# A change to a kernel

A Trainium2 kernel in Tile. Each change is traced through the code before it is run; then its result is given, and at the end why.

## The inputs

From the reference program:

~~~python
D_MODEL = 1024
BATCH = 1
SEQ = 2048
DEPTH = 1
HEAD_DIM = 64
SWA_Q_HEADS = 8
SWA_KV_HEADS = 2
SWA_GROUP = SWA_Q_HEADS // SWA_KV_HEADS
SWA_WINDOW = 128
SB_HEADS = 8
BLOCK = 128
N_EXPERTS = 32
N_GROUPS = 8
EXPERTS_PER_GROUP = N_EXPERTS // N_GROUPS
TOP_K = 2
D_EXPERT = 512
MOE_BLOCK = 128
LN_EPS = 1e-5
DEEPNORM_ALPHA = (2 * DEPTH) ** 0.25
DEEPNORM_BETA = (8 * DEPTH) ** -0.25
PROJ_SIZES = (SWA_Q_HEADS * HEAD_DIM, SWA_KV_HEADS * HEAD_DIM, SWA_KV_HEADS * HEAD_DIM,
              SB_HEADS * HEAD_DIM, SB_HEADS * HEAD_DIM, SB_HEADS * HEAD_DIM,
              D_MODEL, D_MODEL)
VALUE_SLOTS = (2, 5)
kernel_name = "hybrid_swa_stickbreak_groupmoe_deepnorm"
_drawn_inputs = setup_inputs
def setup_inputs(seed: int = 0) -> dict:
    key = jax.random.key(seed)
    ks = jax.random.split(key, 16)
    n_in = sum(PROJ_SIZES)
    col_scale = jnp.concatenate([
        jnp.full((n,), DEEPNORM_BETA if i in VALUE_SLOTS else 1.0, jnp.float32)
        for i, n in enumerate(PROJ_SIZES)])
    d_a = SWA_Q_HEADS * HEAD_DIM
    d_b = SB_HEADS * HEAD_DIM
    nrm = lambda k, shape: jax.random.normal(k, shape, jnp.float32)
    return {
        "x": nrm(ks[0], (BATCH, SEQ, D_MODEL)),
        "w_in": nrm(ks[1], (DEPTH, D_MODEL, n_in)) * (D_MODEL ** -0.5) * col_scale,
        "b_in": 0.02 * nrm(ks[2], (DEPTH, n_in)),
        "attn_sinks": nrm(ks[3], (DEPTH, SWA_Q_HEADS)),
        "w_branch_a": nrm(ks[4], (DEPTH, d_a, D_MODEL)) * (d_a ** -0.5) * DEEPNORM_BETA,
        "w_branch_b": nrm(ks[5], (DEPTH, d_b, D_MODEL)) * (d_b ** -0.5) * DEEPNORM_BETA,
        "w_out": nrm(ks[6], (DEPTH, D_MODEL, D_MODEL)) * (D_MODEL ** -0.5) * DEEPNORM_BETA,
        "ln1_g": 1.0 + 0.02 * nrm(ks[7], (DEPTH, D_MODEL)),
        "ln1_b": 0.02 * nrm(ks[8], (DEPTH, D_MODEL)),
        "w_router": nrm(ks[9], (D_MODEL, N_EXPERTS)) * (D_MODEL ** -0.5),
        "router_bias": 0.01 * nrm(ks[10], (N_EXPERTS,)),
        "w_gate": nrm(ks[11], (DEPTH, N_EXPERTS, D_MODEL, D_EXPERT)) * (D_MODEL ** -0.5),
        "w_up": nrm(ks[12], (DEPTH, N_EXPERTS, D_MODEL, D_EXPERT)) * (D_MODEL ** -0.5) * DEEPNORM_BETA,
        "w_down": nrm(ks[13], (DEPTH, N_EXPERTS, D_EXPERT, D_MODEL)) * (D_EXPERT ** -0.5) * DEEPNORM_BETA,
        "ln2_g": 1.0 + 0.02 * nrm(ks[14], (DEPTH, D_MODEL)),
        "ln2_b": 0.02 * nrm(ks[15], (DEPTH, D_MODEL)),
    }
def setup_inputs(seed=0):
    import zlib
    import numpy as np
    out = dict(_drawn_inputs(seed))
    spreads = {}
    factors = {'b_in': 4.62, 'attn_sinks': 5.38, 'ln2_g': 2.873, 'ln2_b': 2.865}
    for name, (base, spread) in spreads.items():
        noise = np.random.default_rng([zlib.crc32(name.encode()), seed]).standard_normal(out[name].shape)
        drawn = base * np.exp(spread * noise) if base else spread * noise
        out[name] = __import__('jax').numpy.asarray(drawn.astype(out[name].dtype))
    for name, factor in factors.items():
        out[name] = (out[name] * factor).astype(out[name].dtype)
    return out
~~~

## The kernel

This version passes the check below. Parts that the changes do not touch are left out, as marked.

~~~python
import bisect
from contextlib import ExitStack
import numpy as np
import concourse.bass as bass
from concourse.bass import ds
import concourse.tile as tile
from concourse import mybir
from concourse._compat import with_exitstack
F32 = mybir.dt.float32
F32R = mybir.dt.float32r
BF16 = mybir.dt.bfloat16
I32 = mybir.dt.int32
AF = mybir.ActivationFunctionType
OP = mybir.AluOpType
AX = mybir.AxisListType
PSUM = bass.MemoryType.PSUM
T = 2048
D = 1024
KD = 8
HD = 64
HALF = 1024
BLK = 128
NEG = -1.0e30
ROWS = T + 128
CAPB = 192
GRP = (0, 6, 1, 5, 2, 3, 4, 7)
WIDE = (4, 3, 2, 2, 2, 1, 0, 0)
MIX = {4: (0, 1, 2, 3), 3: (0, 3, 1, 2), 2: (0, 2, 1, 3), 1: (1, 0, 2, 3), 0: (0, 1, 2, 3)}
SLOT = [4 * p + r for p in GRP for r in MIX[WIDE[p]]]
BIG = [r < WIDE[p] for p in GRP for r in MIX[WIDE[p]]]
DONE = (1, 3, 5, 7, 9, 11, 14, 16)
NOV = 32
TROW = 33 * ROWS // 128
SYNC = mybir.DependencyInfo(mybir.DependencyClass.Sync, mybir.DependencyReason.DATA)
NOSYNC = mybir.DependencyInfo(mybir.DependencyClass.NoSync, mybir.DependencyReason.DATA)
NPACE = 32 * 48
LEAD = 12.5
LEAD_END = -4.0
ALPHA = 2.0 ** 0.25
EPS = 1e-5
class Layer:
    def __init__(self, ctx, tc, io, scr):
        self.ctx, self.tc, self.nc = ctx, tc, tc.nc
        self.io, self.scr = io, scr
        self.sb = ctx.enter_context(tc.tile_pool(name="sb", bufs=1))
        self.ps = ctx.enter_context(tc.tile_pool(name="ps", bufs=1, space=PSUM))
        self.n = 0
        self.work, self.mark_w, self.mark_i = 0.0, [], []
    BUFS = {"X": 8, "V": 5, "A": 2, "R": 2, "F": 5, "G": 4, "H": 6, "Y": 2, "C": 2, "Z": 3, "B": 4}
    WORDS = {"X": 2048, "V": 2048, "A": 2048, "R": 2056, "F": 1024, "G": 512, "H": 512, "Y": 1024, "C": 256,
             "Z": 1024, "B": 128}
    def t(self, tag, shape, dt=F32, name=None):
        self.n += 1
        w = int(np.prod(shape[1:]))
        assert w <= self.WORDS[tag], (tag, shape)
        return self.sb.tile(shape, dt, name=f"{name or tag}_{self.n}", tag=tag, bufs=self.BUFS[tag])
    def p(self, tag, shape, dt=F32):
        self.n += 1
        return self.ps.tile(shape, dt, name=f"p{tag}_{self.n}", tag=tag, bufs=2)
    def c(self, name, shape, dt=F32, tag=None):
        return self.sb.tile(shape, dt, name=name, tag=tag or name, bufs=1)
    def split(self, src, hi, lo, lo_eng=None):
        nc = self.nc
        nc.scalar.activation(hi, src, AF.Copy)
        (lo_eng or nc.vector).tensor_tensor(lo, src, hi, op=OP.subtract)
    def consts(self):
        nc, io = self.nc, self.io
        ji = self.ji = self.c("ji", [128, 128], I32)
        nc.gpsimd.iota(ji, pattern=[[1, 128]], base=0, channel_multiplier=-1)
        self.ident = self.c("ident", [128, 128])
        nc.vector.tensor_scalar(self.ident, ji, 0.0, None, op0=OP.is_equal)
# ... lines 72 to 74 left out
        nc.vector.tensor_scalar(self.negmask, ji, 0.0, NEG, op0=OP.is_ge, op1=OP.mult)
        self.binT = self.c("binT", [128, 29])
        nc.sync.dma_start(self.binT, io["binT"])
        self.sinks = self.c("sinks", [128, 8])
    def late_consts(self):
        nc, io = self.nc, self.io
        self.bv = self.t("R", [128, 640], F32, "bv")
        nc.sync.dma_start(self.bv, io["bv"].to_broadcast([128, 640]))
        nc.sync.dma_start(self.sinks, io["sinks"].to_broadcast([128, 8]))
        self.ab = self.t("R", [128, 8, 256], F32, "ab")
        nc.sync.dma_start(self.ab, io["alibi"])
    def first_loads(self, j):
        nc = self.nc
        src = self.io["xT"].rearrange("(k p) t -> p k t", p=128)
        wh = self.t("F", [128, KD, 128], F32R, "wh")
        wl = self.t("F", [128, KD, 128], F32R, "wl")
        hi = [self.t("X", [128, 4, 512], F32R, "xh") for _ in range(2)]
        lo = [self.t("X", [128, 4, 512], F32R, "xl") for _ in range(2)]
        for k in range(KD):
            if k % 4 == 0:
                st = self.t("Z", [128, 4, 128], F32, "ws")
                nc.sync.dma_start(st, self.io["w_in"][j][:, k:k + 4])
                self.split(st, wh[:, k:k + 4], wl[:, k:k + 4])
            st = self.t("H", [128, 512], F32, "xs")
# ... lines 99 to 102 left out
    def load_x(self, c):
        nc = self.nc
        hi, lo = [], []
        for q in range(2):
            hi.append(self.t("X", [128, 4, 512], F32R, "xh"))
            lo.append(self.t("X", [128, 4, 512], F32R, "xl"))
        src = self.io["xT"].rearrange("(k p) t -> p k t", p=128)
        for k in range(0, KD, 2):
            st = self.t("Z", [128, 2, 512], F32, "xs")
# ... lines 112 to 115 left out
    def load_w(self, j, tag="F"):
        nc = self.nc
        st = self.t("Z", [128, KD, 128], F32, "ws")
        nc.sync.dma_start(st, self.io["w_in"][j])
        if tag == "F":
            wh = self.t("F", [128, KD, 128], F32R, "wh")
            wl = self.t("F", [128, KD, 128], F32R, "wl")
        else:
            w = self.t(tag, [128, 2, KD, 128], F32R, "w")
            wh, wl = w[:, 0], w[:, 1]
        self.split(st, wh, wl)
        return wh, wl
    def proj(self, ps, w, x, pace=None):
        nc = self.nc
        ins = []
        (wh, wl), (xh, xl) = w, x
        for k in range(KD):
            h, l = xh[k // 4][:, k % 4, :], xl[k // 4][:, k % 4, :]
            ins.append(nc.tensor.matmul(ps, wh[:, k, :], h, start=k == 0, stop=False))
            ins.append(nc.tensor.matmul(ps, wh[:, k, :], l, start=False, stop=False))
            ins.append(nc.tensor.matmul(ps, wl[:, k, :], h, start=False, stop=k == KD - 1))
        if pace is not None:
            for i, q in enumerate(ins):
                f = (pace + i) / NPACE
                at = f * self.work - LEAD + (LEAD - LEAD_END) * f ** 20
                j = bisect.bisect_right(self.mark_w, at) - 1
                if j >= 0:
                    self.tc.add_manual_dep(q.ins, self.mark_i[j].ins.name, NOSYNC, reason="order")
    def qk_tile(self, j, c, x, w):
        nc = self.nc
        ps = self.p("mm", [128, 512])
        self.proj(ps, w, x)
        hi = self.t("G", [128, 512], F32R, "qkh")
        lo = self.t("G", [128, 512], F32R, "qkl")
        b = self.binT[:, j:j + 1]
        nc.scalar.activation(hi, ps, AF.Identity, bias=b)
        nc.vector.scalar_tensor_tensor(lo, ps, b, hi, op0=OP.add, op1=OP.subtract)
        cs = slice(c * 512, (c + 1) * 512)
        nc.sync.dma_start(self.scr["qkh"][j * 128:(j + 1) * 128, cs], hi.bitcast(F32))
        nc.sync.dma_start(self.scr["qkl"][j * 128:(j + 1) * 128, cs], lo.bitcast(F32))
    def v_weights(self, g):
        nc = self.nc
        wv = self.io["w_v"]
        his, los = [], []
        for k0 in (0, 4):
# ... lines 161 to 189 left out
    def load_k(self, row, k0, k1):
        nc = self.nc
        kt = self.t("V", [128, k1 - k0], F32R, "kt")
        nc.sync.dma_start(kt[0:64, :].bitcast(F32), self.scr["qkh"][row:row + 64, k0:k1])
        nc.sync.dma_start(kt[64:128, :].bitcast(F32), self.scr["qkl"][row:row + 64, k0:k1])
        return kt
    def load_v(self, hd, b0, b1):
        vt = self.t("V", [128, b1 - b0, 128], F32R, "vt")
        self.nc.sync.dma_start(vt.bitcast(F32), self.scr["v"][hd, :, b0:b1, :])
        return vt
    def load_q(self, row, q0, q1):
        nc = self.nc
        qt = self.t("V", [128, 2, q1 - q0], F32R, "qt")
        for s, nm in ((0, "qkh"), (1, "qkl")):
            for r in range(2):
                nc.sync.dma_start(qt[r * 64:(r + 1) * 64, s, :].bitcast(F32), self.scr[nm][row:row + 64, q0:q1])
        return qt
    def score(self, z, qt, q0, kt, k0, n, last=True):
        nc = self.nc
        nc.tensor.matmul(z, qt[:, 0, q0:q0 + 128], kt[:, k0:k0 + n], start=True, stop=False)
        return nc.tensor.matmul(z, qt[:, 1, q0:q0 + 128], kt[:, k0:k0 + n], start=False, stop=last)
    def swa(self, half, g, pr):
        nc = self.nc
        b0 = half * 8
# ... lines 214 to 219 left out
        for i in range(8):
# ... lines 221 to 230 left out
            st = self.sb.tile([128, 6, 2], F32, name=f"st{self.n}", tag="st", bufs=4)
# ... lines 232 to 262 left out
    def combine(self, y, o):
        nc = self.nc
        t = self.t("C", [64, 2, 128], F32, "oc")
        nc.scalar.activation(t, o[64:128], AF.Copy)
        return nc.vector.tensor_tensor(y, o[0:64], t, op=OP.add)
    def sb_head(self, half, h):
        nc = self.nc
        b0 = half * 8
# ... lines 271 to 275 left out
        for pj in range(4):
# ... lines 277 to 282 left out
            for c in range(top, -1, -1):
                at = self.t("A", [128, 2, 4, 2, 128], F32R, "at")
                nbs = [min(4, nk - 4 * c) for nk in nks]
                for a in range(2):
# ... lines 287 to 290 left out
                    k0 = c * 512
                    wz = max(w, 256)
                    diag = c == top
                    z = self.p("z", [128, wz])
                    i = self.score(z, qt, (2 * pj + a) * 128, kt, k0, wz, last=not diag)
                    self.work += 2 * max(wz, 256) / 512 * 0.216 + nb * (0.107 + 0.109)
                    self.mark_w.append(self.work)
                    self.mark_i.append(i)
                    if diag:
                        nc.tensor.matmul(z[:, w - 128:w], self.identb, self.negmask, start=False, stop=True)
# ... lines 301 to 304 left out
                    if diag:
                        nc.gpsimd.memset(kp[:, k0 + w:k0 + w + 1], 1.0)
                    init = 1.0 if diag else kp[:, k0 + w:k0 + w + 1]
                    nc.vector.tensor_tensor_scan(kp[:, k0:k0 + w][:, ::-1], z[:, :w][:, ::-1], s[:, :w], init,
                                                 op0=OP.mult, op1=OP.bypass)
                    nc.gpsimd.tensor_tensor(s[:, :w], s[:, :w], kp[:, k0 + 1:k0 + w + 1], op=OP.mult)
                    aT = self.p("aT", [128, nb, 128])
                    for i in range(nb):
                        nc.tensor.transpose(aT[:, i, :], s[:, i * 128:(i + 1) * 128], self.ident)
                    self.split(aT, at[:, 0, :nb, a, :], at[:, 1, :nb, a, :])
                if nbs[0] < nbs[1]:
                    for r in range(2):
                        nc.gpsimd.memset(at[:, r, nbs[1] - 1, 0, :].bitcast(F32), 0.0)
                for i in range(nbs[1] - 1, -1, -1):
                    for r in range(2):
                        nc.tensor.matmul(o, vt[:, 4 * c + i, :], at[:, r, i], start=(c == top and i == nbs[1] - 1 and r == 0),
                                         stop=(c == 0 and i == 0 and r == 1))
            self.combine(ys[:, 2 * (pj % 2):2 * (pj % 2) + 2, :], o)
            if pj % 2 == 1:
                c = half * 2 + pj // 2
                nc.sync.dma_start(self.scr["yT"][512 + h * 64:512 + (h + 1) * 64, c * 512:(c + 1) * 512],
                                  ys.rearrange("p b q -> p (b q)"))
    def gate_tile(self, j, c, x, pace, w):
        nc = self.nc
        ps = self.p("mm", [128, 512])
        self.proj(ps, w, x, pace)
        sg = self.t("G", [128, 512], F32, "sg")
        nc.scalar.activation(sg, ps, AF.Sigmoid, bias=self.binT[:, 13 + j:14 + j])
        nc.sync.dma_start(self.scr["gate"][j * 128:(j + 1) * 128, c * 512:(c + 1) * 512], sg)
    def gates(self, xs, w):
        ws = {(0, 0): w}
        seq = []
        for h in range(2):
            for j in range(0, 16, 2):
                a, b = [(h, j, 0), (h, j, 1)], [(h, j + 1, 0), (h, j + 1, 1)]
                seq += [a[0], b[0], a[1], b[1]] if (h, j) in ((0, 14), (1, 0)) else a + b
        for i, (h, j, ci) in enumerate(seq):
            if (h, j) not in ws:
                ws[h, j] = self.load_w(13 + j)
            self.gate_tile(j, 2 - 2 * h + ci, xs[ci], i * 24, ws[h, j])
            if h == 0 and not any(q[0] == 0 and q[2] == ci for q in seq[i + 1:]):
                xs[ci] = self.load_x(ci)
    def small(self, shape, dt=F32):
        self.n += 1
        return self.sb.tile(shape, dt, name=f"sm_{self.n}", tag="sm" + str(int(np.prod(shape[1:]))),
                            bufs=4 if np.prod(shape[1:]) < 16 else 2 if np.prod(shape[1:]) < 64 else 1)
    def b(self, shape, dt=F32):
        return self.t("B", shape, dt)
    def norm_consts(self, i):
        nc = self.nc
        gb = self.t("V" if i == 1 else "R", [128, 2, D], F32, "gb")
        nc.sync.dma_start(gb[:, 0, :], self.io[f"ln{i}_g"].to_broadcast([128, D]))
        nc.sync.dma_start(gb[:, 1, :], self.io[f"ln{i}_b"].to_broadcast([128, D]))
        return gb
    def rstd(self, var, n=1):
        v = self.nc.vector
        q = (self.small if n < 3 else self.b)([128, 5, n])
        x, hx, w, y = (q[:, i] for i in range(4))
        v.tensor_scalar(x, var, EPS, None, op0=OP.add)
        v.tensor_scalar(y.bitcast(I32), x.bitcast(I32), 1, None, op0=OP.logical_shift_right)
        v.tensor_scalar(hx, var, EPS, 0.5, op0=OP.add, op1=OP.mult)
        v.tensor_scalar(y.bitcast(I32), y.bitcast(I32), -1.0, float(0x5f3759df), op0=OP.mult, op1=OP.add)
        for i in range(3):
            if n == 1:
                v.scalar_tensor_tensor(w, y, hx, y, op0=OP.mult, op1=OP.mult)
            else:
                v.tensor_tensor(w, y, y, op=OP.mult)
                v.tensor_tensor(w, w, hx, op=OP.mult)
            v.scalar_tensor_tensor(y, w, 1.5, y, op0=OP.subtract, op1=OP.mult, reverse0=True)
        return y
    def moments(self, st):
        mv = self.small([128, 2])
        self.nc.vector.bn_aggr(mv, st)
        return mv[:, 0:1], mv[:, 1:2]
    def tail_setup(self):
        nc = self.nc
        io = self.io
# ... lines 382 to 393 left out
        self.rb = self.c("rb", [128, 32])
        nc.sync.dma_start(self.rb, io["rbias"].to_broadcast([128, 32]))
        self.io8 = self.c("io8", [128, 8])
        nc.gpsimd.iota(self.io8, pattern=[[1, 8]], base=-8, channel_multiplier=0, allow_small_or_imprecise_dtypes=True)
        self.tri = self.c("tri", [128, 128], BF16, "negmask")
        nc.vector.tensor_scalar(self.tri, self.ji, 0.0, None, op0=OP.is_gt)
        self.ones = self.c("ones", [128, 128], BF16, "identb")
        nc.vector.memset(self.ones, 1.0)
        self.run = self.c("run", [128, 32], BF16)
        nc.vector.memset(self.run, 0.0)
        self.tok = self.c("tok", [128, 16, 2], I32)
        nc.gpsimd.memset(self.tok, 0)
        nc.gpsimd.iota(self.tok[:, :, 0], pattern=[[128, 16]], base=0, channel_multiplier=1)
        self.irow = self.c("irow", [128, 32])
        nc.gpsimd.iota(self.irow, pattern=[[1, 32]], base=1, channel_multiplier=0, allow_small_or_imprecise_dtypes=True)
        self.icol = self.c("icol", [32, 1])
        nc.gpsimd.iota(self.icol, pattern=[[0, 1]], base=0, channel_multiplier=1, allow_small_or_imprecise_dtypes=True)
        self.lt = self.c("lt", [32, 32])
        nc.vector.tensor_scalar(self.lt, self.ji[0:32, 0:32], 0.0, None, op0=OP.is_lt)
        self.gc = self.c("gc", [128, 96])
        nc.sync.dma_start(self.gc, io["groups"].to_broadcast([128, 96]))
        self.ogs = self.c("ogs", [128, 16, 8], BF16)
        self.grk = self.c("grk", [128, 16], F32, "sinks")
        self.scats = []
        pi = self.t("H", [128, 256], I32, "padi")
        nc.gpsimd.iota(pi, pattern=[[1, 256]], base=0, channel_multiplier=TROW)
        nc.vector.tensor_scalar(pi, pi, 127, None, op0=OP.bitwise_and)
        pad = self.t("H", [128, 256, 2], I32, "pad")
        nc.vector.memset(pad, 0)
        nc.vector.tensor_scalar(pad[:, :, 0], pi, float(T), None, op0=OP.add)
        tv = self.scr["tab"].rearrange("(p r) v -> p r v", r=TROW)
        for i in range(0, TROW, 256):
            n = min(256, TROW - i)
            nc.sync.dma_start(tv[:, i:i + n, :], pad[:, :n, :])
        zz = self.t("Z", [128, D], F32, "zero")
        nc.vector.memset(zz, 0.0)
        nc.sync.dma_start(self.scr["x1"][T:T + 128], zz)
        nc.sync.dma_start(self.scr["y"][T:T + 128], zz)
    def out_weights(self):
        nc = self.nc
        self.woh, self.wol = [], []
        src = self.io["w_out"].rearrange("(k p) n -> p k n", p=128)
        for k0 in range(0, KD, 2):
            wh = self.t("X", [128, 2, D], F32R, "woh")
            wl = self.t("X", [128, 2, D], F32R, "wol")
            for k in range(2):
                st = self.t("Z", [128, D], F32, "wos")
                nc.sync.dma_start(st, src[:, k0 + k, :])
                self.split(st, wh[:, k, :], wl[:, k, :])
            self.woh.append(wh)
            self.wol.append(wl)
    def tail_chunk(self, c):
        nc = self.nc
        cs = slice(c * 512, (c + 1) * 512)
        yh, yl = [], []
        for q in range(2):
            hi = self.t("V", [128, 4, 512], F32R, "yh")
            lo = self.t("V", [128, 4, 512], F32R, "yl")
            m = 1 if c else 2
            for k in range(0, 4, m):
                st = self.t("H" if m == 1 else "Z", [128, m, 512], F32, "yst")
                r = (q * 4 + k) * 128
                nc.sync.dma_start(st, self.scr["yT"][r:r + m * 128, cs].rearrange("(k p) t -> p k t", p=128))
                self.split(st, hi[:, k:k + m, :], lo[:, k:k + m, :])
            yh.append(hi)
            yl.append(lo)
        if c == 0:
            self.out_weights()
        mh = [self.t("A", [128, 4, 512], F32R, "mh") for _ in range(2)]
        ml = [self.t("R", [128, 4, 512], F32R, "ml") for _ in range(2)]
        for n in range(8):
# ... lines 465 to 470 left out
            for q in range(2):
# ... lines 472 to 477 left out
                r = (q * 8 + n) * 128
                nc.sync.dma_start(g, self.scr["gate"][r:r + 128, cs])
                nc.vector.tensor_tensor(g, ps, g, op=OP.mult)
                ms.append(g)
            nc.gpsimd.tensor_tensor(ms[0], ms[0], ms[1], op=OP.add)
            self.split(ms[0], mh[n // 4][:, n % 4, :], ml[n // 4][:, n % 4, :])
        def rows(g0, g1):
            aff = self.t("C", [128, g1 - g0, 32])
            for tb in range(g0, g1):
                self.tail_rows(c, tb, mh, ml, aff[:, tb - g0, :])
            return g0, g1, aff
        def route(g0, g1, aff):
            nc.scalar.activation(aff, aff, AF.Sigmoid)
            self.route(c * 4 + g0, g1 - g0, aff, c == 3 and g1 == 4)
        if c < 3:
            route(*rows(0, 4))
        else:
            for g in ((0, 1), (1, 3), (3, 4)):
                route(*rows(*g))
    def tail_rows(self, c, tb, mh, ml, aff):
        nc = self.nc
        rows = slice(c * 512 + tb * 128, c * 512 + (tb + 1) * 128)
        z = self.t("Z", [128, D], F32, "z")
        nc.sync.dma_start(z, self.io["x"][rows])
        st = self.small([128, 2, 6])
        ts = slice(tb * 128, (tb + 1) * 128)
# ... lines 504 to 515 left out
        for nh in range(2):
            ns = slice(nh * 512, (nh + 1) * 512)
            nc.vector.scalar_tensor_tensor(z[:, ns], z[:, ns], mean, self.gb[:, 0, ns], op0=OP.subtract, op1=OP.mult)
        lg = self.logits(z, "mm" if c == 3 else "o")
        r = self.rstd(var)
        for h, q in ((0, self.bwr), (32, aff)):
            nc.vector.scalar_tensor_tensor(aff, lg[:, h:h + 32], r, q, op0=OP.mult, op1=OP.add)
        if c == 3:
            nc.scalar.activation(z, z, AF.Copy, scale=r)
            nc.gpsimd.tensor_tensor(z, z, self.gb[:, 1], op=OP.add)
        else:
            for nh in range(2):
                ns = slice(nh * 512, (nh + 1) * 512)
                nc.vector.scalar_tensor_tensor(z[:, ns], z[:, ns], r, self.gb[:, 1, ns], op0=OP.mult, op1=OP.add)
        nc.sync.dma_start(self.scr["x1"][rows], z)
        nc.scalar.activation(z, z, AF.Copy, scale=ALPHA)
        nc.sync.dma_start(self.scr["y"][rows], z)
    def logits(self, z, tag):
        nc = self.nc
# ... lines 535 to 548 left out
        return lg
    def route(self, b0, n, aff, last):
        nc = self.nc
        v = nc.vector
# ... lines 553 to 556 left out
        cmp = self.t("H", [128, m, 4, 4], F32, "cmp")
        nc.gpsimd.memset(cmp.rearrange("p m i j -> p m (i j)")[:, :, ::5], 0.0)
        for i in range(4):
            if i:
# ... lines 561 to 565 left out
        v.tensor_reduce(cnt, cmp, axis=AX.X, op=OP.add)
# ... lines 567 to 593 left out
        v.tensor_reduce(sm, ex, axis=AX.X, op=OP.add)
# ... lines 595 to 605 left out
        v.scalar_tensor_tensor(dst, i2, float(ROWS), r2, op0=OP.mult, op1=OP.add)
# ... lines 607 to 668 left out
        inc, exc, base = (k[:, 2].rearrange("p (i g) -> p i g", g=8)[:, i] for i in range(3))
# ... lines 670 to 677 left out
        v.tensor_reduce(rank, m, axis=AX.X, op=OP.add)
        v.tensor_tensor(o, self.gc[:, 72:80, None].to_broadcast(sh), rank[:, None, :].to_broadcast(sh), op=OP.is_equal)
        v.tensor_tensor(m, o, tok[:, None, :].to_broadcast(sh), op=OP.mult)
        v.tensor_reduce(cnt, m, axis=AX.X, op=OP.add)
# ... lines 682 to 706 left out
    def overflow_list(self):
        nc = self.nc
        v = nc.vector
        w = self.b([32, 3, 32])
        n, inc, exc = (w[:, i] for i in range(3))
        x = self.b([32, 4, 32])
        a, m, b, junk = (x[:, i] for i in range(4))
        ni = self.t("C", [32, 32], I32)
        cap = self.gc[0:32, 32:64]
        v.tensor_tensor(a, self.srt[:, 1], cap, op=OP.subtract)
        v.tensor_scalar(a, a, 0.0, 127.0, op0=OP.max, op1=OP.add)
        v.tensor_copy(ni, a)
        v.tensor_scalar(ni, ni, 7, None, op0=OP.logical_shift_right)
        v.tensor_copy(n, ni)
        v.tensor_tensor_scan(inc, n, n, 0.0, op0=OP.add, op1=OP.bypass)
        v.tensor_tensor(exc, inc, n, op=OP.subtract)
        self.ovn = self.c("ovn", [1, 2], I32)
        v.tensor_copy(self.ovn[:, 0:1], inc[0:1, 31:32])
        v.tensor_tensor(self.late[:, 1:2], self.late[:, 0:1], inc[0:1, 31:32], op=OP.add)
        v.tensor_scalar(self.ovn[:, 1:2], self.late[:, 1:2], 1.0, 16.0, op0=OP.min, op1=OP.mult)
        v.tensor_scalar(m, exc, self.icol, None, op0=OP.is_le)
        v.scalar_tensor_tensor(m, inc, self.icol, m, op0=OP.is_gt, op1=OP.mult)
        v.scalar_tensor_tensor(b, exc, -128.0, cap, op0=OP.mult, op1=OP.add)
        r = self.small([32, 6])
        v.scalar_tensor_tensor(junk, m, 1.0, self.srt[:, 0], op0=OP.mult, op1=OP.mult, accum_out=r[:, 0:1])
        v.scalar_tensor_tensor(junk, m, 1.0, b, op0=OP.mult, op1=OP.mult, accum_out=r[:, 1:2])
        v.scalar_tensor_tensor(r[:, 2:3], self.icol, 128.0, r[:, 1:2], op0=OP.mult, op1=OP.add)
        v.tensor_scalar(r[:, 3:4], r[:, 0:1], 1.0, float(ROWS), op0=OP.add, op1=OP.mult)
        v.tensor_tensor(r[:, 4:5], r[:, 2:3], r[:, 3:4], op=OP.add)
        v.tensor_scalar(r[:, 5:6], r[:, 4:5], float(33 * ROWS - 128), None, op0=OP.min)
        po = self.p("o", [1, 2, 32])
        nc.tensor.matmul(po[:, 0], r[:, 0:1], self.ident[0:32, 0:32], start=True, stop=True)
        nc.tensor.matmul(po[:, 1], r[:, 5:6], self.ident[0:32, 0:32], start=True, stop=True)
        self.ove = self.c("ove", [1, 2, NOV], I32)
        v.tensor_copy(self.ove, po)
    def prep(self, e, row, big):
        nc = self.nc
        S = {"e": e, "w": []}
        tb = [self.sb.tile([q, 2], I32, name=f"tb{self.n}_{q}", tag="tb", bufs=8) for q in (128, 64)[:1 + big]]
        self.n += 1
        S["read"] = nc.sync.dma_start(tb[0], self.scr["tab"][ds(row, 128)])
        if big:
            S["read"] = nc.sync.dma_start(tb[1], self.scr["tab"][ds(row + 128, 64)])
        S["tb"] = tb
        xr = []
        for i, q in enumerate((128, 64)[:len(tb)]):
            xg = self.t("Z", [q, D], F32, "xg")
            S["gather"] = nc.gpsimd.indirect_dma_start(
                out=xg, out_offset=None, in_=self.scr["x1"],
                in_offset=bass.IndirectOffsetOnAxis(ap=tb[i][:, 0:1], axis=0))
            xr.append(xg)
        xt = self.t("A", [128, 2, KD, 128], F32R, "xt")
        for q in range(2):
            pt = self.p("aT", [128, 4, 128])
            for k in range(4):
                nc.tensor.transpose(pt[:, k, :], xr[0][:, (q * 4 + k) * 128:(q * 4 + k + 1) * 128], self.ident)
            self.split(pt, xt[:, 0, q * 4:(q + 1) * 4, :], xt[:, 1, q * 4:(q + 1) * 4, :])
        S["xt"] = xt
        if big:
            x3 = self.x3s[:, self.turn % 2]
            self.turn += 1
            pt = self.p("aT", [128, KD, 64])
            for k in range(KD):
                nc.tensor.transpose(pt[:, k, :], xr[1][:, k * 128:(k + 1) * 128], self.ident[0:64, 0:64])
            self.split(pt, x3[:, :, 0, :], x3[:, :, 1, :])
            S["x3"] = x3
        return S
    def weights(self, name, e, i, lo_eng=None, after=None, sync=True):
        nc = self.nc
        st = self.t("V", [128, 2048], F32, "ws")
        d = nc.sync.dma_start(st, self.io[name][ds(e, 1), :, i * 2048:(i + 1) * 2048].rearrange("o p n -> p (o n)"))
        if after is not None:
            self.tc.add_manual_dep(d.ins, after.ins.name, SYNC if sync else NOSYNC, reason="order")
        wh = self.t("X", [128, 2, 2, 512], F32R, "wh")
        wl = self.t("X", [128, 2, 2, 512], F32R, "wl")
        self.split(st, wh.rearrange("p a b n -> p (a b n)"), wl.rearrange("p a b n -> p (a b n)"), lo_eng)
        return wh, wl
    def gate_up(self, S):
        nc = self.nc
        big = "x3" in S
        ps = [self.p("mm", [128, 512]) for _ in range(2)]
        p3 = [self.p("z", [128, 512]) for _ in range(2)] if big else None
        for c in range(4):
            wh, wl = S["w"][c] if c < len(S["w"]) else self.weights("w_gu", S["e"], c)
            for kk in range(2):
                k = 2 * c + kk
                a, z = k == 0, k == KD - 1
                xh, xl = S["xt"][:, 0, k, :], S["xt"][:, 1, k, :]
                for u in range(2):
                    nc.tensor.matmul(ps[u], xh, wh[:, kk, u, :], start=a, stop=False)
                for u in range(2):
                    nc.tensor.matmul(ps[u], xl, wh[:, kk, u, :], start=False, stop=False)
                if big:
                    x3 = S["x3"][:, k].rearrange("p a b -> p (a b)")
                    for u in range(2):
                        nc.tensor.matmul(p3[u], x3, wh[:, kk, u, :], start=a, stop=False)
                    for u in range(2):
                        nc.tensor.matmul(p3[u], x3, wl[:, kk, u, :], start=False, stop=z)
                for u in range(2):
                    nc.tensor.matmul(ps[u], xh, wl[:, kk, u, :], start=False, stop=z)
        S["ps"], S["p3"] = ps, p3
    def hidden(self, S):
        nc = self.nc
        h = self.t("H", [128, 512], F32, "h")
        nc.scalar.activation(h, S["ps"][0], AF.Silu)
        nc.vector.tensor_tensor(h, h, S["ps"][1], op=OP.mult)
        if S["p3"]:
            gu = []
            for u in range(2):
                t = self.t("H", [64, 512], F32, "gu")
                nc.scalar.activation(t, S["p3"][u][64:128], AF.Copy)
                nc.vector.tensor_tensor(t, S["p3"][u][0:64], t, op=OP.add)
                gu.append(t)
            nc.scalar.activation(gu[0], gu[0], AF.Silu)
            nc.vector.scalar_tensor_tensor(gu[0], gu[0], S["tb"][1][:, 1:2].bitcast(F32), gu[1], op0=OP.mult, op1=OP.mult)
        ht = self.t("F", [128, 2, 4, 128], F32R, "ht")
        pt = self.p("aT", [128, 4, 128])
        for k in range(4):
            nc.tensor.transpose(pt[:, k, :], h[:, k * 128:(k + 1) * 128], self.ident)
        self.split(pt, ht[:, 0], ht[:, 1])
        S["ht"] = ht
        if S["p3"]:
            h3 = self.t("G", [128, 4, 2, 64], F32R, "h3")
            pt = self.p("aT", [128, 4, 64])
            for k in range(4):
                nc.tensor.transpose(pt[:, k, :], gu[0][:, k * 128:(k + 1) * 128], self.ident[0:64, 0:64])
            self.split(pt, h3[:, :, 0, :], h3[:, :, 1, :])
            S["h3"] = h3
    def down(self, S):
        nc = self.nc
        big = "h3" in S
        ws = [self.weights("w_dn", S["e"], c) for c in range(2)]
        g = S["tb"][0][:, 1:2].bitcast(F32)
        y = self.t("F", [128, D], F32, "y")
        y3 = self.t("Y", [64, D], F32, "y3") if big else None
        for nh in range(2):
            ns = slice(nh * 512, (nh + 1) * 512)
            po = self.p("o", [128, 512])
            for f in range(4):
                wh, wl = (w[:, f % 2, nh, :] for w in ws[f // 2])
                nc.tensor.matmul(po, S["ht"][:, 0, f, :], wh, start=f == 0, stop=False)
                nc.tensor.matmul(po, S["ht"][:, 1, f, :], wh, start=False, stop=False)
                nc.tensor.matmul(po, S["ht"][:, 0, f, :], wl, start=False, stop=f == 3)
            nc.scalar.activation(y[:, ns], po, AF.Copy, scale=g)
            if big:
                p3 = self.p("o", [128, 512])
                for f in range(4):
                    wh, wl = (w[:, f % 2, nh, :] for w in ws[f // 2])
                    h3 = S["h3"][:, f].rearrange("p a b -> p (a b)")
                    nc.tensor.matmul(p3, h3, wh, start=f == 0, stop=False)
                    nc.tensor.matmul(p3, h3, wl, start=False, stop=f == 3)
                nc.scalar.activation(y3[:, ns], p3[64:128], AF.Copy)
                nc.vector.tensor_tensor(y3[:, ns], p3[0:64], y3[:, ns], op=OP.add)
        for t, yy in zip(S["tb"], (y, y3)):
            nc.gpsimd.indirect_dma_start(out=self.scr["y"], out_offset=bass.IndirectOffsetOnAxis(ap=t[:, 0:1], axis=0),
                                         in_=yy, in_offset=None, compute_op=OP.add)
    def fence(self, i):
        m = self.nc.gpsimd.memset(self.small([128, 1]), 0.0)
        self.tc.add_manual_dep(m.ins, i.ins.name, NOSYNC, reason="order")
        return m
    def experts(self):
        nc = self.nc
        def expert(i):
            return nc.sync.value_load(self.eid[0:1, i:i + 1], min_val=0, max_val=31)
        def start(i, e=None):
            e = expert(i) if e is None else e
            return self.prep(e, e * ROWS + ROWS, BIG[i])
        self.gb = self.norm_consts(2)
        self.x3s, self.turn = self.t("R", [128, 2, KD, 2, 64], F32R, "x3"), 0
        e = expert(0)
        w = [self.weights("w_gu", e, 0, after=self.fence(self.scats[-1]))]
        cur, nxt, old = start(0, e), start(1), None
        w.append(self.weights("w_gu", e, 1, after=nxt["read"], sync=False))
        w.append(self.weights("w_gu", e, 2, after=self.fence(nxt["gather"])))
        cur["w"] = w
        when = {}
        for q, (b0, b1) in enumerate(zip((0,) + DONE, DONE)):
            for b in range(b0, b1):
                when.setdefault(4 * q + 5 + 2 * (b - b0) if q < 6 else 4 * q + 5 + b - b0, []).append(b)
        for i in range(32):
            if i:
                nxt = start(i + 1) if i < 31 else None
            rows = [self.norm_load(b) for b in when.get(i, ())]
            self.gate_up(cur)
            self.hidden(cur)
            for r in rows:
                self.norm_rows(r, "D")
            if old is not None:
                self.down(old)
            old, cur = cur, nxt
            if i == 1:
                self.token_list()
            if i == 8:
                self.overflow_list()
        self.down(old)
        rows = [self.norm_load(b) for b in (14, 15)]
        for r, how in zip(rows, "DA"):
            self.norm_rows(r, how)
    def norm_load(self, b):
        z = self.t("Y", [128, D], F32, "fz")
        at = bass.IndirectOffsetOnAxis(ap=self.lst[:, b, 0:1], axis=0)
        self.nc.gpsimd.indirect_dma_start(out=z, out_offset=None, in_=self.scr["y"], in_offset=at)
        return z, at
    def norm_rows(self, r, how):
        z, at = r
        self.norm(z, how)
        self.nc.gpsimd.indirect_dma_start(out=self.io["out"], out_offset=at, in_=z, in_offset=None)
    def norm(self, x, how):
        nc = self.nc
        g, b = self.gb[:, 0, :], self.gb[:, 1, :]
        if how == "D":
            st = self.small([128, 2, 6])
            for h in range(2):
                nc.vector.bn_stats(st[:, h, :], x[:, h * 512:(h + 1) * 512])
            mean, var = self.moments(st)
            rs = self.rstd(var)
            nc.vector.scalar_tensor_tensor(x, x, mean, g, op0=OP.subtract, op1=OP.mult)
            nc.vector.scalar_tensor_tensor(x, x, rs, b, op0=OP.mult, op1=OP.add)
            return
        y = self.t("F", [128, D], F32, "fy")
        sm = self.small([128, 5])
        nc.scalar.activation(y, x, AF.Copy, accum_out=sm[:, 0:1])
        nc.vector.tensor_scalar(sm[:, 1:2], sm[:, 0:1], -1.0 / D, None, op0=OP.mult)
        nc.scalar.activation(y, x, AF.Square, bias=sm[:, 1:2], accum_out=sm[:, 2:3])
        nc.vector.tensor_scalar(sm[:, 3:4], sm[:, 2:3], 1.0 / D, None, op0=OP.mult)
        rs = self.rstd(sm[:, 3:4])
        nc.vector.tensor_tensor(sm[:, 4:5], sm[:, 1:2], rs, op=OP.mult)
        nc.scalar.activation(x, x, AF.Identity, bias=sm[:, 4:5], scale=rs)
        nc.vector.tensor_tensor(x, x, g, op=OP.mult)
        nc.vector.tensor_tensor(x, x, b, op=OP.add)
    def finish(self, out):
        nc, tc = self.nc, self.tc
        n = nc.values_load(self.ovn[0:1, 0:1], min_val=0, max_val=NOV)
        again = nc.values_load(self.ovn[0:1, 1:2], min_val=0, max_val=16)
        with tc.For_i(0, n, 1) as i:
            e = nc.sync.value_load(self.ove[0:1, 0, ds(i, 1)], min_val=0, max_val=31)
            r = nc.sync.value_load(self.ove[0:1, 1, ds(i, 1)], min_val=0, max_val=33 * ROWS - 128)
            S = self.prep(e, r, False)
            self.gate_up(S)
            self.hidden(S)
            self.down(S)
        with tc.For_i(0, again, 1) as i:
            z = self.t("Y", [128, D], F32, "fz")
            nc.sync.dma_start(z, self.scr["y"][ds(i * 128, 128)])
            self.norm(z, "D")
            nc.sync.dma_start(out[ds(i * 128, 128)], z)
def scratch(nc, kind="Internal"):
    d = {}
    for name, shape, dt in (
            ("qkh", [1664, T], F32), ("qkl", [1664, T], F32), ("v", [10, 128, 16, 128], F32),
            ("yT", [1024, T], F32), ("gate", [2048, T], F32), ("tab", [33 * ROWS, 2], I32), ("list", [T, 2], I32),
            ("x1", [T + 128, D], F32), ("y", [T + 128, D], F32)):
        d[name] = nc.dram_tensor("scr_" + name, shape, dt, kind=kind).ap()
    return d
@with_exitstack
def layer_kernel(ctx, tc, io, scr, stop=None):
    L = Layer(ctx, tc, io, scr)
    w, x0 = L.first_loads(4)
    ws = {4: w}
    for half in range(2):
        ca, cb = 2 * half, 2 * half + 1
        ws[0] = ws.get(0) or L.load_w(0)
        if half == 0:
            ws[1] = L.load_w(1, "V")
            L.consts()
            xs = [x0, L.load_x(1)]
            L.late_consts()
            early = (4, 0, 1)
        else:
            xs = [x0, L.load_x(cb)]
            early = (4, 0)
        for ci in range(2):
            for j in early:
                L.qk_tile(j, ca + ci, xs[ci], ws[j])
        def tile(j):
            w = ws.get(j) or L.load_w(j)
            L.qk_tile(j, ca, xs[0], w)
            L.qk_tile(j, cb, xs[1], w)
# ... lines 985 to 987 left out
        ws = {2: L.load_w(2)}
        wv = L.v_weights(0)
        L.v_part(0, ca, xs[0], wv)
        L.v_part(0, cb, xs[1], wv)
        L.swa(half, 0, 0)
        L.swa(half, 0, 1)
# ... lines 994 to 998 left out
        for j in range(5, 13):
            tile(j)
        ws = {4: L.load_w(4)} if half == 0 else {13: L.load_w(13)}
        wv = L.v_weights(1)
        L.v_part(1, ca, xs[0], wv)
        if half == 0:
            x0 = L.load_x(2)
        L.v_part(1, cb, xs[1], wv)
        if half == 0:
            L.swa(half, 1, 0)
# ... lines 1009 to 1019 left out
        L.tail_chunk(c)
    if stop == "C":
        return
    L.experts()
    L.finish(io["out"])
def host_inputs(inputs):
    g = lambda n: np.asarray(inputs[n])
    x = g("x")[0]
    w = g("w_in")[0]
    b = g("b_in")[0]
    qk = [(0, 512), (512, 640), (768, 1280), (1280, 1792), (2304, 3328), (3328, 4352)]
    cols = np.concatenate([np.arange(a, e) for a, e in qk])
    vcols = np.concatenate([np.arange(640, 768), np.arange(1792, 2304)])
    wq = w[:, cols].reshape(8, 128, 29, 128).transpose(2, 1, 0, 3)
    wv = w[:, vcols].reshape(8, 128, 2, 320).transpose(1, 2, 0, 3)
    i = np.arange(128)[:, None]
    j = np.arange(256)[None, :]
    dist = (i + 128 - j).astype(np.float32)
    ok = (dist >= 0) & (dist < 128)
    al = np.stack([np.where(ok, -np.float32(2.0 ** -(h + 1)) * dist, np.float32(NEG)) for h in range(8)], 1)
    grp = np.zeros((1, 96), np.float32)
    grp[0, 0:32] = SLOT
    grp[0, 64:72] = 7 - np.arange(8)
    grp[0, 72:80] = GRP
    grp[0, 80:88] = 256 * np.array(DONE)
    grp[0, 32:64] = np.where(BIG, CAPB, 128)
    d = {
        "groups": grp, "xT": x.T, "w_in": wq, "w_v": wv, "binT": b[cols].reshape(29, 128).T, "bv": b[vcols][None],
        "sinks": g("attn_sinks"), "alibi": al.astype(np.float32), "x": x,
        "w_br": np.stack([g("w_branch_a")[0], g("w_branch_b")[0]]).reshape(2, 4, 128, 8, 128).transpose(3, 2, 0, 1, 4),
        "w_out": g("w_out")[0], "w_router": g("w_router"), "rbias": g("router_bias")[None],
        "ln1_g": g("ln1_g"), "ln1_b": g("ln1_b"), "ln1_bT": g("ln1_b").reshape(8, 128).T, "ln2_g": g("ln2_g"), "ln2_b": g("ln2_b"),
        "w_gu": np.stack([g("w_gate")[0], g("w_up")[0]], 2).reshape(32, 8, 128, 2, 512).transpose(0, 2, 1, 3, 4)
        .reshape(32, 128, 8192),
        "w_dn": g("w_down")[0].reshape(32, 4, 128, 1024).transpose(0, 2, 1, 3).reshape(32, 128, 4096),
    }
    return {k: np.ascontiguousarray(v) for k, v in d.items()}
def kernel(**inputs):
    import concourse.bacc as bacc
    from concourse.bass_utils import run_bass_kernel_spmd
    nc = bacc.Bacc("TRN2", target_bir_lowering=False, num_devices=1)
    arrays, io = {}, {}
    for name, a in host_inputs(inputs).items():
        arrays["in_" + name] = a
        io[name] = nc.dram_tensor("in_" + name, a.shape, mybir.dt.from_np(a.dtype), kind="ExternalInput").ap()
    io["out"] = nc.dram_tensor("out_0", [T, D], F32, kind="ExternalOutput").ap()
    with tile.TileContext(nc, schedule_with_timeline_sim=True) as tc:
        layer_kernel(tc, io, scratch(nc))
    r = run_bass_kernel_spmd(nc, [arrays], core_ids=[0])
    return r.results[0]["out_0"].reshape(1, T, D)
~~~

## The check

Each version is built for the chip and then run in the instruction-level simulator with its race detector on. The run must end, and the outputs must be finite and agree with the reference within bounds. A version can fail by a data race, a semaphore race, a deadlock, NaN or inf, wrong values, a read of memory that it has not written, or a refusal by the build. The simulator fills memory that was never written with NaN and refuses most reads of bytes that still belong to an earlier tile. Tile gives a tile its slot at its first write; tiles of one tag take their slots in the order in which the code first writes them, while other ready work may be reordered; a deadlock over slots is found when the kernel is built. The race detector takes semaphore waits and drains, with what follows from them, as order. Queue order serves between TensorE's matmuls and transposes, except in the row-tile case below; on another engine it does not order a compute instruction's write after an earlier compute instruction's read, whatever the distance. It also counts as data races, when nothing orders them, two engines on one PSUM bank and 32-partition quadrant, reads included; two matmuls from different row tiles of one tiling mode into one bank and quadrant; and two Pool instructions in which different Q7 cores both read or both write the same 16 partitions, the cores being counted from each operand's start partition. A wait on an engine's compute instruction covers its earlier compute instructions. Most reads of SBUF or PSUM bytes last written under another tensor's name are refused, padding included.

## Change 1, to the kernel above

~~~diff
--- before.py
+++ after.py
@@ -23,14 +23,21 @@
 NEG = -1.0e30
 ROWS = T + 128
 CAPB = 192
-GRP = (0, 6, 1, 5, 2, 3, 4, 7)
+GRP = (0, 6, 1, 7, 2, 5, 3, 4)
 WIDE = (4, 3, 2, 2, 2, 1, 0, 0)
-MIX = {4: (0, 1, 2, 3), 3: (0, 3, 1, 2), 2: (0, 2, 1, 3), 1: (1, 0, 2, 3), 0: (0, 1, 2, 3)}
-SLOT = [4 * p + r for p in GRP for r in MIX[WIDE[p]]]
-BIG = [r < WIDE[p] for p in GRP for r in MIX[WIDE[p]]]
-DONE = (1, 3, 5, 7, 9, 11, 14, 16)
+MIX = (((0, 0), (6, 0), (0, 1), (6, 1), (0, 2), (6, 2), (0, 3), (6, 3)),
+       ((1, 0), (7, 0), (7, 1), (1, 1), (7, 2), (1, 2), (1, 3), (7, 3)),
+       ((2, 0), (5, 1), (2, 1), (2, 2), (5, 0), (2, 3), (5, 2), (5, 3)),
+       ((3, 0), (3, 2), (3, 1), (3, 3)),
+       ((4, 0), (4, 2), (4, 1), (4, 3)))
+SLOT = [4 * p + r for m in MIX for p, r in m]
+BIG = [r < WIDE[p] for m in MIX for p, r in m]
+PART = [p for m in MIX for p, _ in m]
+STAGE = [i for i, m in enumerate(MIX) for _ in m]
+DONE = (3, 7, 11, 13, 16)
+NEED = (0, 3, 3, 7, 7, 11, 13, 16)
 NOV = 32
-TROW = 33 * ROWS // 128
+PADS = 8 * 192
 SYNC = mybir.DependencyInfo(mybir.DependencyClass.Sync, mybir.DependencyReason.DATA)
 NOSYNC = mybir.DependencyInfo(mybir.DependencyClass.NoSync, mybir.DependencyReason.DATA)
 NPACE = 32 * 48
@@ -415,20 +422,12 @@
         self.ogs = self.c("ogs", [128, 16, 8], BF16)
         self.grk = self.c("grk", [128, 16], F32, "sinks")
         self.scats = []
-        pi = self.t("H", [128, 256], I32, "padi")
-        nc.gpsimd.iota(pi, pattern=[[1, 256]], base=0, channel_multiplier=TROW)
-        nc.vector.tensor_scalar(pi, pi, 127, None, op0=OP.bitwise_and)
-        pad = self.t("H", [128, 256, 2], I32, "pad")
-        nc.vector.memset(pad, 0)
-        nc.vector.tensor_scalar(pad[:, :, 0], pi, float(T), None, op0=OP.add)
-        tv = self.scr["tab"].rearrange("(p r) v -> p r v", r=TROW)
-        for i in range(0, TROW, 256):
-            n = min(256, TROW - i)
-            nc.sync.dma_start(tv[:, i:i + n, :], pad[:, :n, :])
+        nc.sync.dma_start(self.scr["tab"].rearrange("(p r) v -> p (r v)", p=128), io["pads"])
         zz = self.t("Z", [128, D], F32, "zero")
         nc.vector.memset(zz, 0.0)
-        nc.sync.dma_start(self.scr["x1"][T:T + 128], zz)
-        nc.sync.dma_start(self.scr["y"][T:T + 128], zz)
+        for i in range(T, T + PADS, 128):
+            nc.sync.dma_start(self.scr["x1"][i:i + 128], zz)
+            nc.sync.dma_start(self.scr["y"][i:i + 128], zz)
     def out_weights(self):
         nc = self.nc
         self.woh, self.wol = [], []
@@ -857,9 +856,20 @@
                     nc.tensor.matmul(p3, h3, wl, start=False, stop=f == 3)
                 nc.scalar.activation(y3[:, ns], p3[64:128], AF.Copy)
                 nc.vector.tensor_tensor(y3[:, ns], p3[0:64], y3[:, ns], op=OP.add)
+        new = []
         for t, yy in zip(S["tb"], (y, y3)):
-            nc.gpsimd.indirect_dma_start(out=self.scr["y"], out_offset=bass.IndirectOffsetOnAxis(ap=t[:, 0:1], axis=0),
-                                         in_=yy, in_offset=None, compute_op=OP.add)
+            st = nc.gpsimd.indirect_dma_start(out=self.scr["y"], out_offset=bass.IndirectOffsetOnAxis(ap=t[:, 0:1], axis=0),
+                                              in_=yy, in_offset=None, compute_op=OP.add)
+            if "slot" in S:
+                for part, o in self.sums:
+                    if part != PART[S["slot"]]:
+                        self.tc.declare_no_dep(st.ins, o.ins, reason="rows of another group")
+                for o in self.reads:
+                    self.tc.declare_no_dep(st.ins, o.ins, reason="rows of another group")
+                for o in new:
+                    self.tc.declare_no_dep(st.ins, o.ins, reason="rows of another token")
+                new.append(st)
+        self.sums += [(PART[S["slot"]], o) for o in new]
     def fence(self, i):
         m = self.nc.gpsimd.memset(self.small([128, 1]), 0.0)
         self.tc.add_manual_dep(m.ins, i.ins.name, NOSYNC, reason="order")
@@ -870,7 +880,9 @@
             return nc.sync.value_load(self.eid[0:1, i:i + 1], min_val=0, max_val=31)
         def start(i, e=None):
             e = expert(i) if e is None else e
-            return self.prep(e, e * ROWS + ROWS, BIG[i])
+            S = self.prep(e, e * ROWS + ROWS, BIG[i])
+            S["slot"] = i
+            return S
         self.gb = self.norm_consts(2)
         self.x3s, self.turn = self.t("R", [128, 2, KD, 2, 64], F32R, "x3"), 0
         e = expert(0)
@@ -879,14 +891,16 @@
         w.append(self.weights("w_gu", e, 1, after=nxt["read"], sync=False))
         w.append(self.weights("w_gu", e, 2, after=self.fence(nxt["gather"])))
         cur["w"] = w
+        self.sums, self.reads, self.rows = [], [], []
         when = {}
-        for q, (b0, b1) in enumerate(zip((0,) + DONE, DONE)):
+        for q, (b0, b1) in enumerate(zip((0,) + DONE[:-1], DONE[:-1])):
+            last = max(i for i in range(32) if STAGE[i] == q)
             for b in range(b0, b1):
-                when.setdefault(4 * q + 5 + 2 * (b - b0) if q < 6 else 4 * q + 5 + b - b0, []).append(b)
+                when.setdefault(last + 3 + (2 if q < 2 else 1) * (b - b0), []).append((q, b))
         for i in range(32):
             if i:
                 nxt = start(i + 1) if i < 31 else None
-            rows = [self.norm_load(b) for b in when.get(i, ())]
+            rows = [self.norm_load(b, q) for q, b in when.get(i, ())]
             self.gate_up(cur)
             self.hidden(cur)
             for r in rows:
@@ -899,18 +913,26 @@
             if i == 8:
                 self.overflow_list()
         self.down(old)
-        rows = [self.norm_load(b) for b in (14, 15)]
-        for r, how in zip(rows, "DA"):
+        rows = [self.norm_load(b, 4, t) for b, t in zip(range(DONE[-2], 16), "YYZ")]
+        for r, how in zip(rows, "ADD"):
             self.norm_rows(r, how)
-    def norm_load(self, b):
-        z = self.t("Y", [128, D], F32, "fz")
+    def norm_load(self, b, stage, tag="Y"):
+        z = self.t(tag, [128, D], F32, "fz")
         at = bass.IndirectOffsetOnAxis(ap=self.lst[:, b, 0:1], axis=0)
-        self.nc.gpsimd.indirect_dma_start(out=z, out_offset=None, in_=self.scr["y"], in_offset=at)
+        g = self.nc.gpsimd.indirect_dma_start(out=z, out_offset=None, in_=self.scr["y"], in_offset=at)
+        done = {PART[i] for i in range(32) if STAGE[i] <= stage}
+        for part, o in self.sums:
+            if part not in done:
+                self.tc.declare_no_dep(g.ins, o.ins, reason="rows of another group")
+        self.reads.append(g)
         return z, at
     def norm_rows(self, r, how):
         z, at = r
         self.norm(z, how)
-        self.nc.gpsimd.indirect_dma_start(out=self.io["out"], out_offset=at, in_=z, in_offset=None)
+        st = self.nc.gpsimd.indirect_dma_start(out=self.io["out"], out_offset=at, in_=z, in_offset=None)
+        for o in self.rows:
+            self.tc.declare_no_dep(st.ins, o.ins, reason="rows of another token")
+        self.rows.append(st)
     def norm(self, x, how):
         nc = self.nc
         g, b = self.gb[:, 0, :], self.gb[:, 1, :]
@@ -955,7 +977,7 @@
     for name, shape, dt in (
             ("qkh", [1664, T], F32), ("qkl", [1664, T], F32), ("v", [10, 128, 16, 128], F32),
             ("yT", [1024, T], F32), ("gate", [2048, T], F32), ("tab", [33 * ROWS, 2], I32), ("list", [T, 2], I32),
-            ("x1", [T + 128, D], F32), ("y", [T + 128, D], F32)):
+            ("x1", [T + PADS, D], F32), ("y", [T + PADS, D], F32)):
         d[name] = nc.dram_tensor("scr_" + name, shape, dt, kind=kind).ap()
     return d
 @with_exitstack
@@ -1041,10 +1063,14 @@
     grp[0, 0:32] = SLOT
     grp[0, 64:72] = 7 - np.arange(8)
     grp[0, 72:80] = GRP
-    grp[0, 80:88] = 256 * np.array(DONE)
+    grp[0, 80:88] = 256 * np.array(NEED)
     grp[0, 32:64] = np.where(BIG, CAPB, 128)
+    pads = np.zeros((33 * ROWS, 2), np.int32)
+    r = np.arange(33 * ROWS)
+    pads[:, 0] = T + (np.maximum(r // ROWS, 1) - 1) // 4 * 192 + r % ROWS % 192
+    pads = pads.reshape(128, -1)
     d = {
-        "groups": grp, "xT": x.T, "w_in": wq, "w_v": wv, "binT": b[cols].reshape(29, 128).T, "bv": b[vcols][None],
+        "groups": grp, "pads": pads, "xT": x.T, "w_in": wq, "w_v": wv, "binT": b[cols].reshape(29, 128).T, "bv": b[vcols][None],
         "sinks": g("attn_sinks"), "alibi": al.astype(np.float32), "x": x,
         "w_br": np.stack([g("w_branch_a")[0], g("w_branch_b")[0]]).reshape(2, 4, 128, 8, 128).transpose(3, 2, 0, 1, 4),
         "w_out": g("w_out")[0], "w_router": g("w_router"), "rbias": g("router_bias")[None],
~~~

### Trace

1. The hunks in order.
- Constants: GRP becomes (0,6,1,7,2,5,3,4). MIX becomes five lists of (group rank, expert rank). SLOT and BIG are rebuilt; PART, STAGE, NEED and PADS=1536 are new; DONE shrinks to five; TROW goes.
- tail_setup: the `padi`/`pad` tiles (tag H) go. `tab` is filled by one DMA from `io["pads"]`, and 12 zero blocks go to each of `x1` and `y`.
- down: `declare_no_dep` between accumulating scatters into `y`, and against earlier gathers.
- experts: `S["slot"]`, new lists, a new `when`, and a last trio on tags Y, Y, Z.
- norm_load/norm_rows: a stage argument and more `declare_no_dep`.
- scratch: `x1` and `y` get T+1536 rows.
- host_inputs: NEED replaces DONE in `grp[0,80:88]`, and `pads` is added.

2. Slots. MIX lengths are 8+8+8+4+4 = 32. Each of the groups 0..7 appears with r = 0..3 once: 0,6 / 1,7 / 2,5 / 3 / 4. SLOT is therefore a permutation of 0..31, and BIG still marks r < WIDE[p], 14 in all. Caps come from `np.where(BIG, CAPB, 128)` in the same slot order, so `overflow_list` agrees with `prep`. How `sort_experts` forms rank 4p+r is left out.

3. The pad table. 33*2176 = 71808 rows, 561 per partition, so `p (r v)` is [128,1122]; `pads.reshape(128,-1)` of [71808,2] is [128,1122] int32. Both sides agree. The largest index is 2048 + 31//4*192 + 191 = 3583, and `x1`/`y` have 3584 rows. The zero loop covers 2048, 2176, ..., 3456, all 12 blocks, before any expert reads. The value word is 0, i.e. 0.0 as a gate. No uninitialised byte remains. TROW has no printed user left; unseen lines are not judged.

4. Are indices unique inside one scatter? The Trainium skill's DMA page says a repeated destination within one accumulating DMA keeps only one addend. An expert's window is offsets 0..127 and then 128..191 of its block, and `r % ROWS % 192` gives 0..191 there, all different. A 128-row overflow window starting at offset 128 or 192 spans fewer than 192 consecutive offsets, so its residues differ too. Real tokens occur once per expert.

5. Can the two scatters of one `down` overlap, given that `for o in new` drops their order? One holds offsets 0..127 and the other 128..191: different tokens and different pads. They touch separate 4 KiB rows.

6. Can scatters of different groups overlap? Their order is dropped when `part != PART[S["slot"]]`. Table block e+1 yields (e+1-1)//4 = e//4, the expert's real group, times 192: each group owns its pad rows. Tokens of two groups differ if both of a token's experts lie in one group. The list code (one rank per token, `is_equal` with GRP at `gc[72:80]`, thresholds 256 per block = two pairs per token) is built on that, though `route` is partly left out. Same-group pairs, which share tokens and pads, keep their dependency. The same page warns that accumulates to the same bytes need a semaphore wait; the retained edges are exactly those.

7. When does a gather run? The last slots of stages 0..3 are 7, 15, 23, 27.
- Stage 0: blocks 0,1,2 at i = 10, 12, 14.
- Stage 1: blocks 3..6 at 18, 20, 22, 24.
- Stage 2: blocks 7..10 at 26..29.
- Stage 3: blocks 11, 12 at 30, 31.
- After the loop: 13, 14, 15.

Slot s is scattered in iteration s+1 through `self.down(old)`, so slot 7 is in iteration 8, before 10; slot 23 in 24, before 26; slot 27 in 28, before 30. All sums of the finished groups are in `self.sums` and keep their edge because `part not in done` is false. All 16 blocks are covered once.

8. Does a block hold only finished tokens? NEED along GRP is 0,3,3,7,7,11,13,16: after 0,6 three blocks, after 1,7 seven, after 2,5 eleven, after 3 thirteen. These match DONE at stage ends. If the counts fall short, `late` should set `ovn[1]` to 16 and `finish` renormalises everything; the comparison itself is left out. Average groups hold 256 tokens, so 384, 896, 1408 and 1664 against roughly 512, 1024, 1536 and 1792 leave slack.

9. Scatters after a gather: `for o in self.reads` drops write-after-read against every earlier gather. By step 7 every group a gather covers has issued all its slots, so a later `st` belongs to another group, whose rows the gather does not name. That holds.

10. Could `declare_no_dep(g.ins, o.ins)` also lose an SBUF slot order? Tag Y has two slots. y3 of slot 6 is written in iteration 7, y3 of slot 8 in iteration 9, fz of block 0 in 10 (over y3 of slot 6, group 0), and fz of block 1 in 12, over y3 of slot 8. That one is group 1, not in {0,6}, so this very pair is declared independent, while `o` reads the bytes that `g` overwrites. Tile, however, frees a slot through a separate release that depends on all accessors of the old tile, so the gather's edge runs to the release and not directly to `o`. On what is known, only the direct `y` edge falls. This is the tightest spot.

11. Does the base value of `y` stay ordered before the first sums? The plain writes by `tail_rows` are not in `self.sums`, so no declaration touches them. How the builder keeps older writers when a newer whole-tensor access is declared independent is unknown, and no verdict rests on it.

12. Python paths. `finish` calls `down` with no "slot": `new` stays empty, the comprehension never evaluates `S["slot"]`, and no KeyError follows. `self.sums` is set before the first `down` at i = 1. The API name `declare_no_dep` is in no printed line of the earlier version.

13. Slots and hangs. One fz per iteration plus at most one y3 fits Y = 2: fz is freed after its `out` scatter and y3 after its sum, both of which depend only on earlier work. Slot 31 is (4,3), not big. The trailing trio takes Y, Y and Z; Z has three slots and its xg tiles are finished. `norm` "A" takes one F tile. At the start, slots 0 and 1 take 2+1 Z tiles, within three.

14. `out` scatters: block lists are disjoint parts of a token permutation, so `self.rows` drops only false edges. The loop in `finish` writes `out` plainly and was never declared independent.

15. Weighing: no printed line yields a certain fault. The riskiest new access is the gather in iteration 12, with its order dropped against group 1's scatter. For DRAM it is closed by PART and the e//4 pads; for the Y slot it is closed by the release. What remains uncertain is how the dependency exemption acts, with a data race the likeliest alternative. The forecast is a pass.

Verdict before the run: it passes the check (chance of passing: 73 in 100).

### Result

The version passed the check. It also gave the right result on a Trainium2 chip.

## Why change 1 passed

A near version produced NaN or inf:

~~~text
output 0 (1, 2048, 1024): relative error nan (under 2e-2 is asked for); farthest at (0, 6, 0): nan for -3.041050910949707; 131072 of 2097152 elements are not finite
~~~

From that version to this one:

~~~diff
--- before.py
+++ after.py
@@ -897,5 +897,5 @@
             last = max(i for i in range(32) if STAGE[i] == q)
             for b in range(b0, b1):
-                when.setdefault(last + 3 + (2 if q < 3 else 1) * (b - b0), []).append((q, b))
+                when.setdefault(last + 3 + (2 if q < 2 else 1) * (b - b0), []).append((q, b))
         for i in range(32):
             if i:
~~~

Each of the row blocks 0 to 12 must be given an iteration that `for i in range(32)` reaches, because a key of `when` above 31 is dropped without any error. `last` is 7, 15, 23 and 27 for stages 0 to 3. With `(2 if q < 2 else 1)` the keys are 10, 12, 14; then 18, 20, 22, 24; then 26, 27, 28, 29; then 30, 31. Blocks 13, 14 and 15 follow the loop through `range(DONE[-2], 16)`. Nothing is lost.

The near version steps by 2 for `q < 3`, so blocks 7 to 10 get keys 26, 28, 30 and 32. `when.get(32)` is never asked. Block 10 is neither gathered nor scattered to `out`, and the optional loop in `finish` evidently did not rewrite it. The message fits exactly: 131072 elements are 128 rows of 1024, one block. Those rows of `out` keep the NaN fill; row 6 is one of them.

The deciding rule comes from the code (the range of `i`); the NaN fill comes from the check's statement. The dependency exemptions were the other risk: dropped pairs name rows of other groups or of other tokens, with the pads of different groups kept apart by `(np.maximum(r // ROWS, 1) - 1) // 4 * 192` and those of one expert by `r % ROWS % 192`.

The trace in hindsight. Step 7 decided it: it ran the new schedule by hand, ended at 30 and 31, and counted "All 16 blocks are covered once". The final weighing put the greatest risk on the gather in iteration 12, while the near version broke on the schedule that step 7 had already closed.

The passing run answers the doubts of steps 10 and 11 for the checker: no race was found on the Y slot or on the base rows of `y`, and step 12's `declare_no_dep` exists. The chip gave the right result in its own run. Steps 2, 6 and 8 rested on left-out lines of `sort_experts`, `route` and `token_list`. Step 10's release rests on the described behaviour of Tile, and the two-slot rotation was assumed.

To carry over. When a change recomputes a dictionary of loop iterations at which work is done, list every key up to the last and compare it with the loop's range, since a key past the end silently drops that block's output.
